# A change to a kernel

A Trainium2 kernel in raw Bass. Each change is traced through the code before it is run; then its result is given, and at the end why.

## The inputs

From the reference program:

~~~python
D_MODEL = 1024
BATCH = 1
SEQ = 256
DEPTH = 2
GRID_W = 64
CTX_LEN = 256
N_MIXERS = 4
Q_BLOCK = 128
ROPE_BASE = 10000.0
EPS = 1e-6
ADA_CHUNKS = 6
RET_HEADS = 4
RET_DK = D_MODEL // RET_HEADS
RET_DV = 2 * RET_DK
RET_CHUNK = 128
DIFF_HEADS = 8
DIFF_DH = D_MODEL // (2 * DIFF_HEADS)
DIFF_DV = 2 * DIFF_DH
NA_HEADS = 16
NA_DH = D_MODEL // NA_HEADS
NA_WIN_H = 8
NA_WIN_W = 16
MLA_HEADS = 16
MLA_Q_RANK = 256
MLA_KV_RANK = 128
MLA_NOPE = 64
MLA_ROPE = 32
MLA_V = 64
MLA_QK = MLA_NOPE + MLA_ROPE
FFN_HIDDEN = -(-8 * D_MODEL // (3 * 256)) * 256
CHUNK = 64
D_FF = 4096
LN_EPS = 1e-5
NORM_EPS = 1e-6
H_A = 4
DK_A = 128
DV_A = 128
CONV_K = 4
A_QK = H_A * DK_A
A_V = H_A * DV_A
H_B = 4
D_B = 128
B_PREV = 8
REL_CLIP = 128
B_W = H_B * D_B
H_C = 8
HKV_C = 2
G_C = H_C // HKV_C
D_C = 64
WINDOW = 128
C_PREV = WINDOW // CHUNK
C_Q = H_C * D_C
C_KV = HKV_C * D_C
N_BRANCH = 3
IN_SPLITS = (A_QK, A_QK, A_V, H_A, H_A, A_V, B_W, B_W, B_W, C_Q, C_KV, C_KV)
D_IN = sum(IN_SPLITS)
def setup_inputs(seed=0):
    out = dict(first_inputs(seed))
    for name, value in second_inputs(seed + 1).items():
        if name != "x":
            out[name + "_2"] = value
    return out
def setup_inputs(seed=0):
    import zlib
    import numpy as np
    out = dict(_drawn_inputs(seed))
    spreads = {}
    factors = {'ret_norm_g': 8.0,
     'diff_q_norm_g': 8.0,
     'diff_k_norm_g': 8.0,
     'diff_lambda': 8.0,
     'diff_subln_g': 25.116,
     'b_in_2': 8.0,
     'a_log_2': 4.779,
     'gdn_norm_g_2': 44.279,
     'rel_bias_2': 29.55,
     'sinks_2': 30.62,
     'b_gate_2': 8.0}
    for name, (base, spread) in spreads.items():
        noise = np.random.default_rng([zlib.crc32(name.encode()), seed]).standard_normal(out[name].shape)
        drawn = base * np.exp(spread * noise) if base else spread * noise
        out[name] = jnp.asarray(drawn.astype(out[name].dtype))
    for name, factor in factors.items():
        out[name] = (out[name] * factor).astype(out[name].dtype)
    return out
~~~

## The kernel

This version passes the check below. Parts that the changes do not touch are left out, as marked.

~~~python
import math
from contextlib import ExitStack
import numpy as np
import concourse.bass as bass
from concourse import mybir
F32 = mybir.dt.float32
F32R = mybir.dt.float32r
ALU = mybir.AluOpType
ACT = mybir.ActivationFunctionType
AX = mybir.AxisListType.X
P = 128
D = 1024
DC = D // P
T = 256
TT = 2 * T
CTX, LAT = slice(0, T), slice(T, TT)
# ... lines 17 to 25 left out
RAW, SPLIT = 4, 2
# ... lines 27 to 42 left out
    for name, tiles, groups in phases:
# ... lines 44 to 55 left out
def build(nc, ws, xt, col1, row1, col2, row2, relb, cst, ret_cst, ret_dist, c64, crow, aw, lnrow, out):
    KB = 1024
    base = -(-nc.sbuf_base // 64) * 64
    def at(name, shape, kb, dtype=F32):
        return nc.alloc_sbuf_tensor_at(name, shape, dtype, offset=base + int(kb * KB) // 32 * 32)
    raw = at("raw", [P, RAW, 16, P], 0)
    w_lo = at("w_lo", [P, RAW, 16, P], 0, F32R)
    w_hi = at("w_hi", [P, SPLIT, 16, P], 32, F32R)
    X = at("X", [P, DC, TT], 48)
    h_hi = at("h_hi", [P, DC, TT], 64, F32R)
    h_lo = at("h_lo", [P, DC, TT], 80, F32R)
    l_hi = at("l_hi", [P, DC, T], 64, F32R)
    l_lo = at("l_lo", [P, DC, T], 72, F32R)
    relB = at("relB", [P, 4, 3 * P], 80)
    rows2 = at("rows2", [P, NROW2], 88)
    bandB = at("bandB", [P, 3 * P], 91)
    bandC = at("bandC", [P, 3 * P], 93)
    cs = at("cs", [P, 6, P], 96)
# ... lines 74 to 81 left out
    lgam = at("lgam", [P, 8], 103.2)
    lam = at("lam", [P, 4], 103.3)
    small = at("small", [P, 16], 103.4)
    softx = at("softx", [P, 2, 16], 103.5)
    rr = at("rr", [P, TT], 104)
    ada_row = at("ada_row", [4, 2, T], 104)
    AR = 106
# ... lines 89 to 104 left out
    y_lo = at("y_lo", [P, 16, TT], AR, F32R)
    gs = at("gs", [P, 2, TT], AR + 84)
# ... lines 107 to 112 stand in the diff
    x_tok = at("x_tok", [P, 2, D], AR + 101.5)
    ln_rows = [at("ln1_rows", [P, 2, D], AR), at("ln2_rows", [P, 2, D], AR + 64)]
    rowsum = at("rowsum", [P, 2, 2], 103.65)
# ... lines 116 to 130 left out
    d_hi = at("d_hi", [P, DC, T], AR + 84, F32R)
    d_lo = at("d_lo", [P, DC, T], AR + 92, F32R)
# ... lines 133 to 140 stand in the diff
    CV = at("CV", [P, 12, T], AR + 48)
    za = at("za", [P, 4, T], AR + 60)
# ... lines 143 to 183 left out
    m_hi = at("m_hi", [P, DC, T], AR + 76, F32R)
    m_lo = at("m_lo", [P, DC, T], AR + 84, F32R)
    with ExitStack() as ctx:
        ps = ctx.enter_context(nc.psum_tensor("ps", [P, 8, 512], F32))
        def sem(name):
            return ctx.enter_context(nc.semaphore(name))
        raw_full = [sem(f"raw_full{s}") for s in range(RAW)]
        (hi_done, lo_done, tile_used, sums_taken, mod_ready, tables_in, params_in, layer_used,
# ... lines 192 to 201 stand in the diff
            "ho_turned", "ho_copied", "ada_taken"))
        (lam_dot, lam_exp, qk_ready, qk_sq, qk_sums, qk_sums_taken, qk_std, drot_ready, drot_taken,
         s_ready, s_max, s_exp, s_prob, s_turned, s_copied, so_ready, so_taken, so_sq, so_sum, so_var,
         so_std) = map(sem, (
            "lam_dot", "lam_exp", "qk_ready", "qk_sq", "qk_sums", "qk_sums_taken", "qk_std", "drot_ready", "drot_taken", "s_ready", "s_max", "s_exp", "s_prob", "s_turned", "s_copied", "so_ready",
            "so_taken", "so_sq", "so_sum", "so_var", "so_std"))
        (kswap_ready, kswap_taken, conv_silu, n_sq, n_sum, n_var, n_std,
         b_s, b_max, b_exp, b_prob, b_turned, b_copied, b_o, b_taken, bias_ready) = map(sem, (
# ... lines 210 to 212 left out
        (g_mid, g_lin, g_exp, g_ln, g_rate, gd_ready, gd_sums, gd_taken, gd_exp, gd_turned,
         gd_diff, gd_decay, gd_kk, inv_ready, inv_p, inv_pc, inv_done, inv_next, uw_ready,
         uw_taken, sc_w, sc_v, sc_s, sc_next, go_sq, go_sum, go_var, go_std, out_done) = map(sem, (
# ... lines 216 to 219 left out
        waits_passed, ada_turned, cond_ready, cols_in, tables_ready, consts_in = map(sem, ("waits_passed", "ada_turned", "cond_ready", "cols_in", "tables_ready", "consts_in"))
        go_copied, block_ready = map(sem, ("go_copied", "block_ready"))
        (kc_in, za_in, conv_qk, conv_v, ba_in, ba_twice, gates_ready, k_taken, v_turned, v_taken) = map(sem, (
            "kc_in", "za_in", "conv_qk", "conv_v", "ba_in", "ba_twice", "gates_ready", "k_taken", "v_turned",
            "v_taken"))
        uu_ready = sem("uu_ready")
        half_done = sem("half_done")
        part_done, x_ready, hi_half, first_hi, sq_added = map(sem, (
            "part_done", "x_ready", "hi_half", "first_hi", "sq_added"))
        y_part, mu_ready, rstd_ready, z_ready, part_mu, s0_ready, z_turned, x_turned, x_copied, rows_in, m_ready = map(sem, (
# ... lines 230 to 242 stand in the diff
            count = total - first if count is None else count
            turns = count // per
            done = 0
            if turns > 1:
                with eng.Fori(0, turns) as i:
                    for u in range(per):
                        body(i, u, n0 + first + u, i * (per // 4) + layer * (NL // 4))
                done = turns * per
            for u in range(done, count):
                body(0, u, n0 + first + u, layer * (NL // 4))
# ... lines 253 to 255 left out
        FFN_IN_ADA = [2, 1] * 11
        FFN_OUT_ADA = [2, 2, 2, 2, 2, 2, 2, 1, 0, 0, 0]
# ... lines 258 to 262 left out
        def group(phase, layer, g):
            return layer * GL + g + PH[phase][1]
        def raw_slot(s):
            return s % RAW
        def pair(phase, g):
# ... lines 268 to 273 stand in the diff
            g += PH[phase][1]
            return 2 * (g % 2) + g // 2 % 2
        @block.sync
        def _(sp):
# ... lines 278 to 286 left out
            sp.wait_ge(block_ready, DC * (NORMS + 1))
            sp.dma_start(out, X[:, :, LAT]).then_inc(out_done, 16)
            sp.wait_ge(out_done, 16)
        @block.gpsimd
        def _(pool):
            pool.dma_start(cs[:], cst[:, 0:768].rearrange("p (a b) -> p a b", b=P)).then_inc(consts_in, 16)
            pool.dma_start(lgam[:], row1[:, 0:8]).then_inc(logit_in, 16)
            pool.wait_ge(tile_used, ADA_FIRST - 1 + SPLIT)
            pool.dma_start(c_rows[:], crow.rearrange("p (a b) -> p a b", b=D)).then_inc(c_rows_in, 16)
            pool.dma_start(dist[:], ret_dist).then_inc(dist_in, 16)
            pool.dma_start(rope_r[:], ret_cst).then_inc(tables_in, 16)
            pool.wait_ge(sums_taken, group("ffn_out0", 0, 2) + 2)
# ... lines 299 to 328 left out
        def _(pe):
            mm = nc.tensor.matmul
            def pass_wait():
                pe.sem_inc(waits_passed)
# ... lines 333 to 340 left out
            def wait_tile(s, turn):
                pe.wait_ge(lo_done, turn * 4 + s + 1)
            def wide(phase, layer, rhs_hi, rhs_lo, width, first=0, count=None, ring=False, blocks=None, early=None):
                if width == T and not ring:
                    pe.wait_ge(sums_taken, group(phase, layer, first + 2))
                    pass_wait()
                def body(i, u, s, turn):
                    wait_tile(s, turn)
                    ahead = 1 if width == TT else -1
                    pe.wait_ge(sums_taken, group(phase, layer, i * 4 + first + u + ahead))
                    b = pair(phase, first + u) if width == TT else bank(phase, first + u)
                    o = [ps[:, b + mi, 0:TT] if width == TT else ps[:, b, mi * T:(mi + 1) * T] for mi in range(2)]
                    if blocks is not None and first + u == 0:
                        for c in range(DC):
                            pe.wait_ge(block_ready, blocks + c + 1)
                            pass_wait()
                            for mi in range(2):
                                ins = product(o[mi], mi * DC + c, s, rhs_hi[:, c, :], rhs_lo[:, c, :],
                                              c == 0 and (mi == 0 or width == TT),
                                              c == DC - 1 and (mi == 1 or width == TT))
                    else:
                        for mi in range(2):
                            if mi and early is not None:
                                early(first + u)
                            for c in range(DC):
# ... lines 366 to 371 stand in the diff
                    pe.wait_ge(sums_taken, group(phase, layer, i * 4 + first + u + (1 if nblk == 4 else -1)))
                    b = pair(phase, first + u) if nblk == 4 else bank(phase, first + u)
                    for kb in range(nblk):
                        o = ps[:, b + kb // 2, (kb % 2) * T:(kb % 2 + 1) * T].rearrange("p (a b) -> p a b", b=P)
                        for c in range(DC):
                            tok = slice(kb * P, kb * P + P)
                            ins = product_rows(o, slice(c, 16, DC), s, x_hi[:, c, tok], x_lo[:, c, tok],
                                               c == 0, c == DC - 1)
                    ins.then_inc(tile_used, 1)
                    if after is not None:
                        after(u)
                tiles(phase, layer, pe, body, first, count, per=4 if after is None else 16)
            def deep(phase, layer, rhs_hi, rhs_lo, width, parts, complete, early=None):
                def body(i, u, s, turn):
                    wait_tile(s, turn)
                    q = u % parts
                    if q == 0:
                        pe.wait_ge(sums_taken, group(phase, layer, u // parts + 1))
                    if u == parts - 1:
                        pe.wait_ge(operand_ready, complete)
                        pass_wait()
                    b = pair(phase, u // parts)
                    for mi in range(2):
                        if mi and early is not None:
                            early(u)
                        for c in range(DC):
                            ins = product(ps[:, b + mi, 0:width], mi * DC + c, s, rhs_hi[:, q * DC + c, :],
                                          rhs_lo[:, q * DC + c, :], q == 0 and c == 0, q == parts - 1 and c == DC - 1)
                    ins.then_inc(tile_used, 1)
                tiles(phase, layer, pe, body, per=4 * parts)
            def ffn_out(phase, cols, number, after=None):
                width = cols.stop - cols.start
                pe.wait_ge(sums_taken, group(phase, 0, 2))
                def body(first):
                    def run(i, u, s, turn):
                        wait_tile(s, turn)
                        for ci in range(2):
                            blk = bass.ds(i * 8 + 2 * (u + first) + ci, 1)
                            for m in range(DC):
                                ins = product(ps[:, m, 0:width], ci * DC + m, s, hid_hi[:, blk, cols], hid_lo[:, blk, cols],
                                              first == 0 and ci == 0, False)
                        ins.then_inc(tile_used, 1)
                    return run
# ... lines 415 to 427 left out
            def squares(q, cols, some, sq, bank_=5):
                width = cols.stop - cols.start
                for c in some:
                    pe.wait_ge(sq_ready, q * DC + c + 1)
                    pass_wait()
                    ins = mm(ps[:, bank_, 0:width], ones, sq[:, c, 0:width], start=c == 0, stop=c == DC - 1)
                if c == DC - 1:
                    ins.then_inc(square_sum, 1)
            def added_squares(q, width, sq, number):
# ... lines 437 to 443 stand in the diff
                    ready(u)
                    if u < total - 1:
                        order = [(ci, tb, cg) for ci in range(2) for tb in range(2) for cg in range(2)]
                    else:
# ... lines 448 to 454 stand in the diff
                        if u == total - 1 and ci == 1 and (tb, cg) != (1, 1):
                            ins.then_inc(y_part, 1)
                    ins.then_inc(tile_used, 1)
                tiles(phase, layer, pe, body, per=16)
# ... lines 459 to 473 stand in the diff
                for c in range(DC):
                    nc.tensor.transpose(ps[:, 4 + 2 * (c % 2), (c // 2) * P:(c // 2 + 1) * P], x_tok[:, 0, c * P:c * P + P], ident)
                for c in (0, 2, 4, 6, 1, 3, 5, 7):
                    if c < 2:
                        pe.wait_ge(z_ready, n * 3 + 2 + c)
                        pass_wait()
# ... lines 480 to 497 left out
            def ada_rows_raw(t, bank_):
                pe.wait_ge(raw_full[raw_slot(t)], 16 * (t // RAW + 1))
# ... lines 500 to 533 left out
            def ret_scores(h, part):
# ... lines 535 to 538 left out
                for kb in range(3 * part, 3 * part + 3):
                    own, cols = (kb, LAT) if kb < 4 else (kb - 4, CTX)
# ... lines 541 to 775 left out
            for t in (2, 3):
# ... lines 777 to 780 left out
                        ins = product(ps[:, t, mi * T:(mi + 1) * T], mi * DC + c, s, d_hi[:, c, :], d_lo[:, c, :],
                                      c == 0, c == DC - 1)
# ... lines 783 to 805 stand in the diff
                have(2)
                wide("w_in", layer, l_hi, l_lo, T, 4, 8, ring=True)
                values("w_in", layer, l_hi, l_lo, 2, 12, 2)
                wide("w_in", layer, l_hi, l_lo, T, 14, 2, ring=True)
                def key_value(i, u, s, turn):
                    wait_tile(s, turn)
                    pe.wait_ge(sums_taken, group("w_in", layer, 15))
# ... lines 813 to 822 left out
                def rates(i, u, s, turn):
                    wait_tile(s, turn)
                    pe.wait_ge(sums_taken, group("w_in", layer, 16))
# ... lines 826 to 1038 left out
                pass_wait()
# ... lines 1040 to 1043 left out
                def branch(i, u, s, turn):
                    wait_tile(s, turn)
                    for half in range(2):
                        g = 2 * (u + 4) + half
                        pe.wait_ge(sums_taken, group("w_br", layer, g + 1))
# ... lines 1049 to 1054 left out
                have(3)
                tiles("w_br", layer, pe, branch, 4, 2)
# ... lines 1057 to 1067 stand in the diff
        def _(act):
            fn = nc.scalar.activation
            def split_hi(s, turn):
                act.wait_ge(raw_full[raw_slot(s)], turn * 16 + 16 * (s // 4 + 1))
                act.wait_ge(tile_used, turn * 4 + s + 1)
                nc.scalar.copy(w_hi[:, s % SPLIT], raw[:, raw_slot(s)]).then_inc(hi_done, 1)
# ... lines 1074 to 1081 left out
            def next_hi(q, s, turn, half):
                if half == 0:
                    act.wait_ge(raw_full[raw_slot(s)], turn * 16 + 16 * (s // 4 + 1))
# ... lines 1085 to 1087 left out
            def squares(q, cols, some, sq):
                for c in some:
                    fn(sq[:, c, 0:cols.stop - cols.start], X[:, c, cols], ACT.Square).then_inc(sq_ready, 1)
            def scales(q, cols, gains, hi, sq=None):
                for c in range(DC):
                    act.wait_ge(scaled, q * DC + c + 1)
# ... lines 1094 to 1110 left out
            def layer_norm(n, phase, layer, j):
# ... lines 1112 to 1134 left out
                def high(c):
                    if c % 2 == 0:
                        act.wait_ge(x_even, n * 3 + c // 2)
                    nc.scalar.copy(l_hi[:, c, :], X[:, c, LAT]).then_inc(normed, 1)
# ... lines 1139 to 1150 left out
            def ada_gains(layer, which, parts):
                def of(c):
                    return [(part, (mod[:, layer, 8 * (which + 1) + c, j:j + 1], mod[:, layer, 8 * which + c, j:j + 1]))
                            for part, j in parts]
# ... lines 1155 to 1170 stand in the diff
               ).then_inc(silu_c_ready, 1)
            def ada_hi(t, used, count):
                act.wait_ge(raw_full[raw_slot(t)], 16 * (t // RAW + 1))
                if used:
                    act.wait_ge(tile_used, used + SPLIT)
                nc.scalar.copy(w_hi[:, t % SPLIT], raw[:, raw_slot(t)]).then_inc(hi_done, count)
# ... lines 1177 to 1180 left out
            for c in range(DC):
                fn(SQ[:, c, :], X[:, c, :], ACT.Square).then_inc(sq_ready, 1)
            ada_hi(4, 3, 1)
            ada_hi(5, 4, 1)
            act.wait_ge(square_sum, 1)
            fn(root0[:], ps[:, 5, :], ACT.Ln, scale=1.0 / D, bias=eps_col[:, 0:1])
            act.drain()
            fn(root0[:], root0[:], ACT.Exp, scale=-0.5).then_inc(std_ready, 1)
            ada_hi(7, 6, 2)
            ada_hi(8, 5, 1)
            act.wait_ge(mod_scaled, 1)
            act.wait_ge(mod_ready, ADA_FIRST)
            for c in range(DC):
                act.wait_ge(scaled, c + 1)
# ... lines 1195 to 1198 left out
                else:
                    act.drain()
                    nc.scalar.copy(h_hi[:, c, :], SQ[:, c, :]).then_inc(normed, 2)
# ... lines 1202 to 1204 left out
            def next_aT(many):
                for _ in range(many):
                    n = next(aT_count)
                    if n >= 2:
                        act.wait_ge(aT_used, n - 1)
                    act.dma_start(aT[:, n % 2], aw[n]).then_inc(aT_full[n % 2], 16)
            act.wait_ge(c_rows_in, 16)
# ... lines 1212 to 1221 stand in the diff
                    next_aT(plan[u + 1])
                return body
            def ret_decays(i, u, s, turn):
                split_hi(s + SPLIT, turn)
                next_aT(RET_QKV_ADA[u + 1] if u else 0)
                h = u // 2
                if u == 1:
                    act.wait_ge(lgam_ready, 1)
                    act.wait_ge(dist_in, 16)
                if u % 2 == 1:
                    if h:
                        act.wait_ge(decays_ready, h)
                    for d in range(2):
                        fn(expd[:, d], dist[:, d], ACT.Exp, scale=lgam[:, 4 * d + h:4 * d + h + 1]
                           ).then_inc(decays_exp, 1)
# ... lines 1237 to 1363 left out
            act.wait_ge(sums_taken, group("diff_out", 0, 3) + 2)
            squares(3, LAT, range(6), SQ_LAT)
            last = PH["diff_out"][0] + 3 + SPLIT
            next_hi(3, last, 0, 0)
            act.wait_ge(sums_taken, group("diff_out", 0, 4) + 2)
            squares(3, LAT, range(6, DC), SQ_LAT)
            next_hi(3, last, 0, 1)
# ... lines 1371 to 1387 stand in the diff
                act.wait_ge(params_in, layer * 48 + 48)
                layer_norm(layer * 3, "ff1_out", layer, 0)
                def in_split(i, u, s, turn):
                    if u == 15:
                        n = s + SPLIT
                        act.wait_ge(raw_full[raw_slot(n)], turn * 16 + 16 * (n // 4 + 1))
                        act.wait_ge(tile_used, turn * 4 + n + 1)
                        nc.scalar.copy(w_hi[:, n % SPLIT, 0:DC, 0:8], raw[:, raw_slot(n), 0:DC, 0:8]).then_inc(hi_done, 1)
                    else:
                        split_hi(s + SPLIT, turn)
                    if u == 9:
                        act.wait_ge(za_in, layer + 1)
                        fn(za[:], za[:], ACT.Silu).then_inc(za_ready, 1)
# ... lines 1401 to 1405 left out
                    elif u == 16:
                        act.wait_ge(conv_v, layer + 1)
                        fn(CV[:, 8:12], CV[:, 8:12], ACT.Silu).then_inc(conv_silu, 1)
# ... lines 1409 to 1413 left out
                def gate_out(k, function):
# ... lines 1415 to 1418 left out
                    for mi in range(2):
                        blk = (2 * k + 8 + mi) % 24
# ... lines 1421 to 1438 left out
                for r in range(8):
                    act.wait_ge(b_max, layer * 8 + r + 1)
                    sx = sxb[:, r % 2]
                    for qb, own in ((0, slice(0, P)), (1, slice(P, 3 * P))):
                        for a in range(1 if r < 4 else 2):
                            n = 2 * qb + a
                            t = TT2[:, r % 2, a, own]
                            ins = fn(t, t, ACT.Exp, bias=sx[:, 4 + n:5 + n], scale=1.0 if r < 4 else 0.125,
                                     accum_out=sx[:, 8 + n:9 + n])
# ... lines 1448 to 1469 left out
                fn(gsuf[:], gsuf[:], ACT.Exp).then_inc(gd_exp, 1)
# ... lines 1471 to 1473 left out
                fn(DT[:], DT[:], ACT.Exp).then_inc(gd_decay, 1)
# ... lines 1475 to 1491 left out
                only_split("w_br", layer, 4)
# ... lines 1493 to 1499 stand in the diff
                layer_norm(layer * 3 + 2, "ff2_out", layer, 2)
        @block.vector
        def _(dve):
            tt, ts, stt, copy = (nc.vector.tensor_tensor, nc.vector.tensor_scalar, nc.vector.scalar_tensor_tensor,
                                 nc.vector.tensor_copy)
            def split_lo(s, turn):
                dve.wait_ge(hi_done, turn * 4 + s + 1)
                tt(w_lo[:, raw_slot(s)], raw[:, raw_slot(s)], w_hi[:, s % SPLIT].bitcast(F32), ALU.subtract
                   ).then_inc(lo_done, 1)
            aT_count = iter(range(len(ADA_HALVES)))
            def ada_halves(many):
                for _ in range(many):
# ... lines 1512 to 1518 left out
                    stt(aT[:, n % 2], aT[:, n % 2], 1.0, c_rows[:, 1], ALU.mult, ALU.mult,
                        accum_out=mod[:, l, b, 1:2]).then_inc(aT_used, 1)
# ... lines 1521 to 1529 left out
            def each(phase, layer, take, first=0, count=None, per=4, split_first=False, ada=None):
                def body(i, u, s, turn):
                    if split_first:
                        split_lo(s + SPLIT, turn)
                    dve.wait_ge(tile_used, turn * 4 + s + 1 + SPLIT)
                    take(i, u)
                    if not split_first:
                        split_lo(s + SPLIT, turn)
                    if ada is not None:
                        ada_halves(ada[u])
                tiles(phase, layer, dve, body, first, count, per if ada is None else 32)
            def halves(hi, lo, src):
                copy(hi, src)
                dve.drain()
                return tt(lo, src, hi.bitcast(F32), ALU.subtract)
            def next_lo(q, s, half, own=None, own_hi=None):
# ... lines 1546 to 1549 left out
                own, own_hi = (raw_slot(s), s % SPLIT) if own is None else (own, own_hi)
# ... lines 1551 to 1554 left out
            def lo_part(q, c, lo, hi, v):
                dve.wait_ge(normed, q * DC + c + 1)
                tt(lo[:, c, :], v, hi[:, c, :].bitcast(F32), ALU.subtract).then_inc(block_ready, 1)
            def norm(q, cols, hi, lo, sq, then=None):
                width = cols.stop - cols.start
                dve.wait_ge(std_ready, q + 1)
                for c in range(DC + 2):
                    if c < DC:
                        tt(sq[:, c, 0:width], X[:, c, cols], rr[:, 0:width], ALU.mult).then_inc(scaled, 1)
# ... lines 1564 to 1566 left out
                copy(small[:, 15:16], small[:, 14:15]).then_inc(operand_ready, 1)
            def add_squares(q, width, sq):
                dve.wait_ge(sq_ready, q * DC + 6)
                tt(sq[:, 0:2, 0:width], sq[:, 0:2, 0:width], sq[:, 2:4, 0:width], ALU.add)
                dve.drain()
                tt(sq[:, 0:2, 0:width], sq[:, 0:2, 0:width], sq[:, 4:6, 0:width], ALU.add)
                dve.drain()
                tt(sq[:, 0, 0:width], sq[:, 0, 0:width], sq[:, 1, 0:width], ALU.add).then_inc(sq_added, 1)
            def layer_norm(n, phase, layer, j, factor):
# ... lines 1576 to 1582 stand in the diff
                    ts(negmu[:, tb:tb + 1], rowsum[:, tb, 0:1], rowsum[:, tb, 1:2], -1.0 / D, ALU.add, ALU.mult
                       ).then_inc(mu_ready, 1)
                def weights_lo(s, count, half):
                    next_lo(3 + 2 * n + count, s + turn * 4, half, raw_slot(s), s % SPLIT)
# ... lines 1587 to 1596 left out
                ts(lnt[:, 0:1], rowsum[:, 1, 0:1], -2.0 / D, None, ALU.mult).then_inc(part_mu, 1)
# ... lines 1598 to 1602 left out
                ts(x_tok[:, 0], x_tok[:, 0], negmu[:, 0:1], inv_std[:, 0:1], ALU.add, ALU.mult).then_inc(z_ready, 1)
# ... lines 1604 to 1645 left out
                copy(small[:, 15:16], small[:, 14:15]).then_inc(operand_ready, 1)
            def own_rows(j, layer, tb):
                if tb == 0:
                    dve.wait_ge(rows_in, layer * 32 + 16 * j + 16)
                x = x_tok[:, tb]
                tt(x, x, ln_rows[j][:, 0], ALU.mult)
                dve.drain()
# ... lines 1653 to 1669 stand in the diff
            dve.sem_inc(sums_taken, 2)
            dve.sem_inc(layer_used, 1)
            nc.vector.memset(small[:], 0.0)
# ... lines 1673 to 1678 left out
            halves(cond4[:, :, 0:2], cond4[:, :, 2:4], silu_c[:]).then_inc(cond_ready, 1)
# ... lines 1680 to 1689 left out
            def one_more(*chunks):
# ... lines 1691 to 1693 left out
                ins.then_inc(mod_scaled, 1)
# ... lines 1695 to 1708 left out
            for t in range(ADA_FIRST):
# ... lines 1710 to 1722 left out
                elif t == 6:
                    dve.wait_ge(x_in, 16)
                    dve.wait_ge(std_ready, 1)
# ... lines 1726 to 1735 left out
            for c in range(2, DC):
                first_parts(c)
                if c == 5:
                    split_lo(ADA_FIRST + 1, 0)
            dve.drain()
# ... lines 1741 to 1750 stand in the diff
            dve.drain()
            tt(rr[:, 8:16], rr[:, 8:16], small[:, 0:8], ALU.mult)
            dve.drain()
            tt(small[:, 8:16], small[:, 8:16], rr[:, 8:16], ALU.mult)
            dve.drain()
            stt(lgam[:], lgam[:], 0.0, small[:, 8:16], ALU.min, ALU.subtract).then_inc(lgam_ready, 1)
            def take_qk(i, u):
                b = pair("ret_qkv", u)
                copy(QK[:, bass.ds(i * 8 + 2 * u, 2), :], ps[:, b:b + 2, :]).then_inc(sums_taken, 1)
            def make_decays(h):
                dve.wait_ge(dist_in, 16)
                dve.wait_ge(decays_exp, 2 * h + 2)
                tt(expd[:, :, 2:4], expd[:, :, 2:4], dist[:, 2:4, 2:4], ALU.mult)
                dve.drain()
                tt(DM[:, h], expd[:, 0], expd[:, 1], ALU.add).then_inc(decays_ready, 1)
# ... lines 1766 to 1813 left out
            def take_g(i, u):
                dve.wait_ge(silu_ready, i * 4 + u + 1)
                for mi in range(2):
                    blk = i * 8 + 2 * u + mi
                    own = i * 4 + 2 * (u // 2) + 8 * (u % 2) + mi
# ... lines 1819 to 2002 left out
            each("diff_out", 0, take_diff_out, 0, 3, per=8)
# ... lines 2004 to 2006 left out
            take_diff_out(0, 3)
# ... lines 2008 to 2014 stand in the diff
            ffn_out("ffn_out1", 1, 1, lat)
            for c in range(5, DC):
                first_lo(c)
            split_lo(PH["ffn_out1"][0] + 10 + SPLIT, 0)
            dve.drain()
            copy(small[:, 15:16], small[:, 14:15]).then_inc(operand_ready, 1)
            for layer in range(LAYERS2):
# ... lines 2022 to 2028 stand in the diff
                def conv_step(st):
                    for tap in (0, 1) if st % 2 == 0 else (2, 3):
                        for blk in (st - st % 2, st - st % 2 + 1):
                            w = cols2[:, C_CONV + tap * 12 + blk:C_CONV + tap * 12 + blk + 1]
                            x = QKVp[:, blk, tap:tap + T]
# ... lines 2034 to 2118 left out
                def soft_max(r):
# ... lines 2120 to 2135 left out
                    else:
                        top, low, far = (sx[:, i:i + 4].rearrange("p (q h) -> p q h", h=2) for i in (0, 4, 16))
# ... lines 2138 to 2164 left out
                def two_rates():
                    dve.wait_ge(ba_twice, layer + 1)
                    for hp, half in enumerate(HALVES):
                        own = ps[half, 3, 0:32].rearrange("p (n h) -> p h n", h=8)
# ... lines 2169 to 2351 left out
                halves(o_hi[:, 0:4, :], o_lo[:, 0:4, :], oA[:]).then_inc(operand_ready, 1)
# ... lines 2353 to 2355 left out
                def last_branch(i, u):
# ... lines 2357 to 2365 left out
                    if u == 1:
                        dve.drain()
                        copy(small[:, 15:16], small[:, 14:15]).then_inc(operand_ready, 1)
                tiles("w_br", layer, dve, lambda i, u, s, turn: (last_branch(i, u), split_lo(s + SPLIT, turn)), 4, 2)
                tiles("w_out", layer, dve, lambda i, u, s, turn: split_lo(s + SPLIT, turn), 0, 2)
                layer_norm(layer * 3 + 1, "w_out", layer, 1, 1.0 / ALPHA)
# ... lines 2372 to 2379 stand in the diff
def blocks1024(w):
    return w.reshape(8, P, -1, 2, P).transpose(2, 1, 3, 0, 4).reshape(-1, P, 16, P)
# ... lines 2382 to 2444 left out
def kernel(**inp):
# ... lines 2446 to 2449 left out
    ada = blocks1024(a["ada_w"][0])
# ... lines 2451 to 2460 left out
    for l in range(LAYERS2):
        for k in ("1", "2"):
            if k == "2":
                w = a["w_in_2"][l]
                small = np.zeros((D, 2 * P), f32)
# ... lines 2466 to 2517 left out
~~~

## The check

Each version is built for the chip and then run in the instruction-level simulator with its race detector on. The run must end, and the outputs must be finite and agree with the reference within bounds. A version can fail by a data race, a semaphore race, a deadlock, NaN or inf, wrong values, a read of memory that it has not written, or a refusal by the build. The simulator fills memory that was never written with NaN and refuses most reads of bytes that still belong to an earlier tile.

## Change 1, to the kernel above

~~~diff
--- before.py
+++ after.py
@@ -107,6 +107,8 @@
     gp = at("gp", [P, 2, TT], AR + 88)
     hid_hi = at("hid_hi", [P, FFN_B, TT], AR, F32R)
     hid_lo = at("hid_lo", [P, FFN_B, TT], AR + 44, F32R)
+    h_both = at("h_both", [P, 2, DC, TT], 64, F32R)
+    l_both = at("l_both", [P, 2, DC, T], 64, F32R)
     fs = at("fs", [P, 2, TT], AR + 88)
     c_rows = at("c_rows", [P, 2, D], AR + 101)
     aT = at("aT", [P, 2, D], AR + 92)
@@ -133,8 +135,8 @@
     lamv = at("lamv", [P, 4, 64], AR + 100)
     fh_hi = at("fh_hi", [P, FF_B, T], AR, F32R)
     fh_lo = at("fh_lo", [P, FF_B, T], AR + 32, F32R)
-    gs2 = at("gs2", [P, 2, T], AR + 88)
-    gp2 = at("gp2", [P, 2, T], AR + 92)
+    ag = at("ag", [P, 2, 2, T], AR + 88)
+    low_part = at("low_part", [P, 2, 2, T], AR + 92)
     gate = at("gate", [P, 24, T], AR)
     o_hi = at("o_hi", [P, 12, T], AR + 24, F32R)
     o_lo = at("o_lo", [P, 12, T], AR + 36, F32R)
@@ -192,10 +194,10 @@
          x_in, silu_c_ready, operand_ready, silu_ready) = map(sem, (
             "hi_done", "lo_done", "tile_used", "sums_taken", "mod_ready", "tables_in", "params_in",
             "layer_used", "x_in", "silu_c_ready", "operand_ready", "silu_ready"))
-        (sq_ready, square_sum, std_ready, scaled, normed, lgam_exp, lgam_one,
-         lgam_ln, decays_exp, decays_ready, lgam_ready) = map(sem, (
+        (sq_ready, square_sum, std_ready, scaled, normed, lgam_linear, lgam_curve,
+         decays_exp, decays_ready, lgam_ready) = map(sem, (
             "sq_ready", "square_sum", "std_ready", "scaled", "normed",
-            "lgam_exp", "lgam_one", "lgam_ln", "decays_exp", "decays_ready", "lgam_ready"))
+            "lgam_linear", "lgam_curve", "decays_exp", "decays_ready", "lgam_ready"))
         (rot_ready, rot_taken, att_ready, att_decayed, ho_ready, ho_var, ho_std, ho_normed, ho_turned, ho_copied,
          ada_taken) = map(sem, (
             "rot_ready", "rot_taken", "att_ready", "att_decayed", "ho_ready", "ho_var", "ho_std", "ho_normed",
@@ -230,13 +232,14 @@
             "y_part", "mu_ready", "rstd_ready", "z_ready", "part_mu", "s0_ready", "z_turned", "x_turned", "x_copied", "rows_in",
             "m_ready"))
         x_even = sem("x_even")
+        low_ready, halves_added = sem("low_ready"), sem("halves_added")
         shifted = sem("shifted")
         unit_done = sem("unit_done")
         d_ready = sem("d_ready")
         aT_full = [sem(f"aT_full{n}") for n in range(2)]
         aT_used, c_rows_in, c_rows_ready = map(sem, ("aT_used", "c_rows_in", "c_rows_ready"))
-        (logit_in, dist_in, lam_in, band_in, mod_scaled, lgam_abs, za_ready) = map(sem, (
-            "logit_in", "dist_in", "lam_in", "band_in", "mod_scaled", "lgam_abs", "za_ready"))
+        (logit_in, dist_in, lam_in, band_in, mod_scaled, za_ready) = map(sem, (
+            "logit_in", "dist_in", "lam_in", "band_in", "mod_scaled", "za_ready"))
         block = ctx.enter_context(nc.Block())
         def tiles(phase, layer, eng, body, first=0, count=None, per=4):
             n0, _, total = PH[phase]
@@ -268,6 +271,8 @@
             return 2 * ((PH[phase][1] + g) % 2)
         HALVES = [slice(0, 64), slice(64, P)]
         BESIDE_HEADS = [10] * 4 + [14] * 4 + [8] * 2
+        def ring(u):
+            return 2 * (u % 4)
         def low_bank(phase, g):
             return (g + PH[phase][1]) % 2
         def bank(phase, g):
@@ -366,6 +371,23 @@
                                 ins = product(o[mi], mi * DC + c, s, rhs_hi[:, c, :], rhs_lo[:, c, :], c == 0, c == DC - 1)
                     ins.then_inc(tile_used, 1)
                 tiles(phase, layer, pe, body, first, count, per=4 if early is None else 16)
+            def wide_both(phase, layer, rhs, first=0, count=None, blocks=None):
+                def body(i, u, s, turn):
+                    wait_tile(s, turn)
+                    pe.wait_ge(sums_taken, group(phase, layer, i * 4 + first + u - 1))
+                    for n in range(2 * DC):
+                        c, mi = (n // 2, n % 2) if blocks is not None else (n % DC, n // DC)
+                        if blocks is not None and mi == 0:
+                            pe.wait_ge(block_ready, blocks + c + 1)
+                            pass_wait()
+                        o, blk = ps[:, ring(first + u) + mi, :], mi * DC + c
+                        mm(o.rearrange("p (a b) -> p a b", b=T), w_hi[:, s % SPLIT, blk], rhs[:, :, c, :], start=c == 0, stop=False)
+                        ins = mm(o[:, 0:T], w_lo[:, raw_slot(s), blk], rhs[:, 0, c, :], start=False, stop=c == DC - 1)
+                    ins.then_inc(tile_used, 1)
+                if blocks is not None:
+                    pe.wait_ge(sums_taken, group(phase, layer, first + 2))
+                    pass_wait()
+                tiles(phase, layer, pe, body, first, count)
             def values(phase, layer, x_hi, x_lo, nblk, first, count, after=None):
                 def body(i, u, s, turn):
                     wait_tile(s, turn)
@@ -437,7 +459,7 @@
                 pe.wait_ge(sq_added, number)
                 pass_wait()
                 mm(ps[:, 5, 0:width], ones, sq[:, 0, 0:width], start=True, stop=False)
-            def rows_out(phase, layer, x_hi, x_lo, ready):
+            def rows_out(phase, layer, x_hi, x_lo, ready, low):
                 total = PH[phase][2]
                 def body(i, u, s, turn):
                     wait_tile(s, turn)
@@ -448,7 +470,7 @@
                         order = [(ci, tb, cg) for tb in range(2) for cg in range(2) for ci in range(2)]
                     for ci, tb, cg in order:
                         tok = slice(tb * P, tb * P + P)
-                        o = ps[:, 4 + tb + 2 * cg, :].rearrange("p (a b) -> p a b", b=P)
+                        o = ps[:, low + tb + 2 * cg, :].rearrange("p (a b) -> p a b", b=P)
                         k = 2 * u + ci
                         ins = product_rows(o, slice(8 * ci + 4 * cg, 8 * ci + 4 * cg + 4), s, x_hi[:, k, tok], x_lo[:, k, tok],
                                            k == 0, k == 2 * total - 1)
@@ -459,15 +481,12 @@
             def ff_out(phase, in_phase, layer, complete):
                 def ready(u):
                     if u == 0:
-                        pe.wait_ge(x_copied, layer + 1)
-                        pass_wait()
-                    elif u == 14:
                         pe.wait_ge(sums_taken, group(in_phase, layer, 30) + 2)
                         pass_wait()
                     elif u == 15:
                         pe.wait_ge(operand_ready, complete)
                         pass_wait()
-                rows_out(phase, layer, fh_hi, fh_lo, ready)
+                rows_out(phase, layer, fh_hi, fh_lo, ready, 0)
             def turned_norm(n):
                 pe.wait_ge(z_ready, n * 3 + 1)
                 pass_wait()
@@ -783,23 +802,28 @@
                 ins.then_inc(tile_used, 1)
             added_squares(3, T, SQ_LAT, 2)
             squares(3, LAT, range(6, DC), SQ_LAT)
-            wide("ffn_in1", 0, h_hi[:, :, LAT], h_lo[:, :, LAT], T, 0, 4, blocks=3 * DC)
+            wide_both("ffn_in1", 0, h_both[:, :, :, LAT], 0, 1, blocks=3 * DC)
             pe.wait_ge(operand_ready, 7)
-            wide("ffn_in1", 0, h_hi[:, :, LAT], h_lo[:, :, LAT], T, 4, ring=True)
+            wide_both("ffn_in1", 0, h_both[:, :, :, LAT], 1, 1)
+            wide_both("ffn_in1", 0, h_both[:, :, :, LAT], 2)
             pe.wait_ge(operand_ready, 8)
             ffn_out("ffn_out1", slice(0, T), 1)
             for layer in range(LAYERS2):
                 def have(k):
                     pe.wait_ge(operand_ready, layer * 7 + 9 + k)
                     pass_wait()
-                wide("ff1_in", layer, l_hi, l_lo, T, 0, 4, blocks=layer * 3 * DC + 4 * DC)
-                have(0)
+                wide_both("ff1_in", layer, l_both, 0, 1, blocks=layer * 3 * DC + 4 * DC)
                 for tb in range(2):
                     for c in range(DC):
                         tok = slice(T + tb * P, T + tb * P + P)
                         ins = nc.tensor.transpose(ps[:, 4 + 2 * tb + c // 4, (c % 4) * P:(c % 4 + 1) * P], X[:, c, tok], ident)
                 ins.then_inc(x_turned, 1)
-                wide("ff1_in", layer, l_hi, l_lo, T, 4, ring=True)
+                have(0)
+                wide_both("ff1_in", layer, l_both, 1, 1)
+                pe.wait_ge(x_copied, layer + 1)
+                pass_wait()
+                wide_both("ff1_in", layer, l_both, 2, 2)
+                wide_both("ff1_in", layer, l_both, 4)
                 ff_out("ff1_out", "ff1_in", layer, layer * 7 + 10)
                 turned_norm(layer * 3)
                 wide("w_in", layer, l_hi, l_lo, T, 0, 4, blocks=layer * 3 * DC + 5 * DC)
@@ -1057,11 +1081,12 @@
                 def merged(u):
                     pe.wait_ge(m_ready, layer * 4 + u + 1)
                     pass_wait()
-                rows_out("w_out", layer, m_hi, m_lo, merged)
+                rows_out("w_out", layer, m_hi, m_lo, merged, 4)
                 turned_norm(layer * 3 + 1)
-                wide("ff2_in", layer, l_hi, l_lo, T, 0, 4, blocks=layer * 3 * DC + 6 * DC)
+                wide_both("ff2_in", layer, l_both, 0, 1, blocks=layer * 3 * DC + 6 * DC)
                 have(5)
-                wide("ff2_in", layer, l_hi, l_lo, T, 4, ring=True)
+                wide_both("ff2_in", layer, l_both, 1, 3)
+                wide_both("ff2_in", layer, l_both, 4)
                 ff_out("ff2_out", "ff2_in", layer, layer * 7 + 15)
                 turned_norm(layer * 3 + 2)
         @block.scalar
@@ -1155,16 +1180,20 @@
                 return of
             def swiglu(phase, layer, dst, width, number, first=0, count=None):
                 def body(i, u, s, turn):
-                    if width == T:
-                        split_hi(s + SPLIT, turn)
-                    b = pair(phase, u) if width == TT else bank(phase, u)
+                    b = pair(phase, u)
                     act.wait_ge(tile_used, turn * 4 + s + 1 + SPLIT)
                     act.wait_ge(sums_taken, group(phase, layer, i * 4 + first + u + 1))
                     fn(dst[:, u % 2, 0:width], ps[:, b, 0:width], ACT.Silu).then_inc(silu_ready, 1)
-                    if width == TT:
-                        split_hi(s + SPLIT, turn)
-                        next_aT((FFN_IN_ADA + FFN_OUT_ADA)[u + 1])
-                tiles(phase, layer, act, body, first, count, per=4 if width == T else 32)
+                    split_hi(s + SPLIT, turn)
+                    next_aT((FFN_IN_ADA + FFN_OUT_ADA)[u + 1])
+                def body_both(i, u, s, turn):
+                    b, own = ring(first + u), (first + u) % 2
+                    act.wait_ge(tile_used, turn * 4 + s + 1 + SPLIT)
+                    nc.scalar.copy(low_part[:, own], ps[:, b:b + 2, T:TT]).then_inc(low_ready, 1)
+                    split_hi(s + SPLIT, turn)
+                    act.wait_ge(halves_added, layer * 64 + i * 4 + first + u + number - 30 + 1)
+                    fn(ag[:, (first + u) % 2, 0], ag[:, (first + u) % 2, 0], ACT.Silu).then_inc(silu_ready, 1)
+                tiles(phase, layer, act, body if width == TT else body_both, first, count, per=4 if width == T else 32)
             both = [(CTX, 0), (LAT, 1)]
             act.wait_ge(cols_in, 16)
             fn(silu_c[:], cols1[:, C_COND:C_COND + 16].rearrange("p (a b) -> p a b", b=2), ACT.Silu
@@ -1212,10 +1241,10 @@
             fn(c_rows[:], c_rows[:], ACT.Silu).then_inc(c_rows_ready, 1)
             logs_and_exps()
             next_aT(2)
-            act.wait_ge(lgam_abs, 1)
-            fn(small[:, 0:8], small[:, 0:8], ACT.Exp).then_inc(lgam_exp, 1)
-            act.wait_ge(lgam_one, 1)
-            fn(small[:, 8:16], rr[:, 0:8], ACT.Ln).then_inc(lgam_ln, 1)
+            act.wait_ge(lgam_linear, 1)
+            fn(small[:, 0:8], small[:, 0:8], ACT.Exp).then_inc(lgam_curve, 1)
+            act.wait_ge(lgam_linear, 2)
+            fn(small[:, 8:16], rr[:, 0:8], ACT.Ln).then_inc(lgam_curve, 1)
             def split_ada(phase, plan):
                 def body(i, u, s, turn):
                     split_hi(s + SPLIT, turn)
@@ -1371,17 +1400,18 @@
             rms_root(3, T)
             act.wait_ge(mod_scaled, 4)
             scales(3, LAT, ada_gains(1, 3, [(slice(0, T), 1)]), h_hi[:, :, LAT], SQ_LAT)
-            swiglu("ffn_in1", 0, fs, T, 30)
+            swiglu("ffn_in1", 0, None, T, 30)
             only_split("ffn_out1", 0, 0, 10)
             for c in range(DC):
                 act.wait_ge(x_ready, DC + c + 1)
                 nc.scalar.copy(l_hi[:, c, :], X[:, c, LAT]).then_inc(first_hi, 1)
             only_split("ffn_out1", 0, 10, 1)
             for layer in range(LAYERS2):
-                swiglu("ff1_in", layer, gs2, T, 52, 0, 4)
+                swiglu("ff1_in", layer, None, T, 52, 0, 1)
                 act.wait_ge(x_turned, layer + 1)
                 nc.scalar.copy(x_tok[:].rearrange("p a (b c) -> p (a b) c", b=2), ps[:, 4:8, :]).then_inc(x_copied, 1)
-                swiglu("ff1_in", layer, gs2, T, 52, 4)
+                swiglu("ff1_in", layer, None, T, 52, 1, 3)
+                swiglu("ff1_in", layer, None, T, 52, 4)
                 logs_and_exps()
                 only_split("ff1_out", layer, 0, 14, per=16)
                 split_halves("ff1_out", layer)
@@ -1493,7 +1523,7 @@
                 only_split("w_out", layer, 0, 2)
                 split_halves("w_out", layer)
                 layer_norm(layer * 3 + 1, "w_out", layer, 1)
-                swiglu("ff2_in", layer, gs2, T, 84)
+                swiglu("ff2_in", layer, None, T, 84)
                 logs_and_exps()
                 only_split("ff2_out", layer, 0, 14, per=16)
                 split_halves("ff2_out", layer)
@@ -1576,7 +1606,7 @@
                 last, turn = PH[phase][0] + PH[phase][2] - 1, layer * (NL // 4)
                 def add(tb, cg):
                     x = x_tok[:, tb, cg * 512:cg * 512 + 512]
-                    stt(x, ps[:, 4 + tb + 2 * cg, :], factor, x, ALU.mult, ALU.add, accum_out=rowsum[:, tb, cg:cg + 1]
+                    stt(x, ps[:, (4 if phase == "w_out" else 0) + tb + 2 * cg, :], factor, x, ALU.mult, ALU.add, accum_out=rowsum[:, tb, cg:cg + 1]
                         ).then_inc(sums_taken, 1)
                 def mean(tb):
                     dve.drain()
@@ -1653,17 +1683,30 @@
                 tt(x, x, ln_rows[j][:, 1], ALU.add)
             def swiglu(phase, layer, gates, prods, hi, lo, width, number, ada=None, first=0, count=None, after=None):
                 def take(i, u):
-                    b = pair(phase, u) if width == TT else bank(phase, u)
-                    up = ps[:, b + 1, 0:TT] if width == TT else ps[:, b, T:TT]
+                    b = pair(phase, u)
+                    up = ps[:, b + 1, 0:TT]
                     dve.wait_ge(silu_ready, layer * 64 + i * 4 + first + u + number + 1)
                     tt(prods[:, u % 2, 0:width], gates[:, u % 2, 0:width], up, ALU.mult)
                     dve.drain()
                     blk = bass.ds(i * 4 + first + u, 1)
                     halves(hi[:, blk, 0:width], lo[:, blk, 0:width], prods[:, u % 2:u % 2 + 1, 0:width]
                            ).then_inc(sums_taken, 1)
+                def body_both(i, u, s, turn):
+                    b, own = ring(first + u), (first + u) % 2
+                    dve.wait_ge(low_ready, layer * 64 + i * 4 + first + u + number - 30 + 1)
+                    tt(ag[:, own], ps[:, b:b + 2, 0:T], low_part[:, own], ALU.add).then_inc(halves_added, 1)
+                    split_lo(s + SPLIT, turn)
+                    dve.wait_ge(silu_ready, layer * 64 + i * 4 + first + u + number + 1)
+                    tt(ag[:, own, 1], ag[:, own, 0], ag[:, own, 1], ALU.mult)
+                    dve.drain()
+                    blk = bass.ds(i * 4 + first + u, 1)
+                    halves(hi[:, blk, 0:T], lo[:, blk, 0:T], ag[:, own, 1:2]).then_inc(sums_taken, 1)
                     if after is not None:
                         after(u)
-                each(phase, layer, take, first, count, split_first=width == T, ada=ada)
+                if width == TT:
+                    each(phase, layer, take, first, count, ada=ada)
+                else:
+                    tiles(phase, layer, dve, body_both, first, count)
                 if count is None:
                     dve.drain()
                     copy(small[:, 15:16], small[:, 14:15]).then_inc(operand_ready, 1)
@@ -1741,10 +1784,10 @@
             copy(small[:, 15:16], small[:, 14:15]).then_inc(operand_ready, 1)
             dve.drain()
             dve.wait_ge(logit_in, 16)
-            stt(small[:, 0:8], lgam[:], -1.0, lgam[:], ALU.mult, ALU.min).then_inc(lgam_abs, 1)
-            dve.wait_ge(lgam_exp, 1)
-            ts(rr[:, 0:8], small[:, 0:8], 1.0, None, ALU.add).then_inc(lgam_one, 1)
-            dve.wait_ge(lgam_ln, 1)
+            stt(small[:, 0:8], lgam[:], -1.0, lgam[:], ALU.mult, ALU.min).then_inc(lgam_linear, 1)
+            dve.wait_ge(lgam_curve, 1)
+            ts(rr[:, 0:8], small[:, 0:8], 1.0, None, ALU.add).then_inc(lgam_linear, 1)
+            dve.wait_ge(lgam_curve, 2)
             ts(rr[:, 8:16], rr[:, 0:8], -1.0, 1e-30, ALU.add, ALU.max)
             dve.drain()
             nc.vector.reciprocal(rr[:, 8:16], rr[:, 8:16])
@@ -2008,7 +2051,7 @@
             next_lo(3, last + SPLIT, 0)
             next_lo(3, last + SPLIT, 1)
             norm(3, LAT, h_hi[:, :, LAT], h_lo[:, :, LAT], SQ_LAT)
-            swiglu("ffn_in1", 0, fs, fs, hid_hi, hid_lo, T, 30)
+            swiglu("ffn_in1", 0, None, None, hid_hi, hid_lo, T, 30)
             def first_lo(c):
                 dve.wait_ge(first_hi, c + 1)
                 tt(l_lo[:, c, :], X[:, c, LAT], l_hi[:, c, :].bitcast(F32), ALU.subtract).then_inc(block_ready, 1)
@@ -2022,7 +2065,7 @@
                 def ff_out(phase, n, j):
                     tiles(phase, layer, dve, lambda i, u, s, turn: split_lo(s + SPLIT, turn), 0, 14, per=16)
                     layer_norm(layer * 3 + n, phase, layer, j, 0.5 / ALPHA)
-                swiglu("ff1_in", layer, gs2, gp2, fh_hi, fh_lo, T, 52)
+                swiglu("ff1_in", layer, None, None, fh_hi, fh_lo, T, 52)
                 dve.wait_ge(x_copied, layer + 1)
                 dve.wait_ge(params_in, layer * 48 + 48)
                 ff_out("ff1_out", 0, 0)
@@ -2372,8 +2415,8 @@
                 def own_after(u):
                     if u in (1, 3):
                         own_rows(1, layer, u // 2)
-                swiglu("ff2_in", layer, gs2, gp2, fh_hi, fh_lo, T, 84, None, 0, 4, own_after)
-                swiglu("ff2_in", layer, gs2, gp2, fh_hi, fh_lo, T, 84, None, 4)
+                swiglu("ff2_in", layer, None, None, fh_hi, fh_lo, T, 84, None, 0, 4, own_after)
+                swiglu("ff2_in", layer, None, None, fh_hi, fh_lo, T, 84, None, 4)
                 ff_out("ff2_out", 2, 2)
                 dve.drain()
                 copy(small[:, 15:16], small[:, 14:15]).then_inc(layer_used, 1)
~~~

### Trace

1. Hunks in order.
   - New views `h_both`, `l_both` at 64. `gs2`/`gp2` (2 KiB each) become `ag`, `low_part` (4 KiB each) at AR+88 and AR+92.
   - `lgam_exp/one/ln/abs` become `lgam_linear/curve`. New `low_ready`, `halves_added`.
   - `ring(u)=2*(u%4)` and PE `wide_both`.
   - `rows_out` takes a base bank; `ff_out` uses 0 and its waits change.
   - `ffn_in1`, `ff1_in` and `ff2_in` go to `wide_both`; transposes and `have(0)` swap, and the `x_copied` wait moves.
   - ACT `swiglu` gets `body_both`; calls are split 1/3/rest.
   - DVE: `add` bank base, `body_both`, lgam waits, call arguments.

2. Addresses. `h_both` has 2·8·512·4 = 32 KiB, 64..96: index 0 is `h_hi` (64), index 1 `h_lo` (80). `l_both` is 16 KiB: `l_hi` 64, `l_lo` 72. Both match, so the existing hi copies and lo subtractions write the bytes read. `block_ready` comes from the lo subtraction, which follows the completed hi copy, so it covers both halves.

3. Does `low_part` (AR+92..96) or the larger `ag` (AR+88..92) hit live data? `hid_lo` ends at AR+88 (22 blocks × 2 KiB = 44 from AR+44); `fh_lo` ends at AR+64; `ln_rows[1]` is AR+64..72; `x_tok` starts at AR+101.5. `aT` at AR+92 must be dead, since `d_lo` occupies it in diff_out. `d_lo`, `d_hi` and `m_lo` are last read by PE; ACT writes `low_part` after `tile_used` of the first tile of the next phase, and DVE writes `ag` after `low_ready`. Other buffers in left-out lines cannot be checked.

4. Arithmetic of `wide_both`. Bank o: w_hi times (hi | lo) fills 512 columns, then w_lo times hi is added to columns 0:256. The sum of the two halves is the former three-product result. `start` at c==0 is one clear per bank, with mi in separate banks, so interleaving c and mi in the `blocks` order clears nothing of another group. Columns T:TT never see `stop`; the Trainium skill's page on PSUM says last_mm has no observable effect, and the old blocks branch also stopped only in its second half. Output is 512 fp32, exactly one bank.

5. Ring depth. `dve.sem_inc(sums_taken, 2)` gives an offset of 2. Group g waits for G+g-1, so g-3 groups of the phase are taken, i.e. 0..g-4. g=4 reuses banks 0,1 and needs group 0 taken: 4-3 = 1. g=31 needs 28 taken, giving groups 0..27, slot 3 of group 27. The first tile additionally waits G+2, so every earlier phase's group is taken. Closed.

6. Loops. ffn_in1 has 22 tiles: PE 1, 1, then 20 = 5 turns of 4; ACT and DVE 5 turns plus u=20,21 with i=0. ff: PE 1,1,2,28 or 1,3,28 (7 turns); ACT 1,3,28 or 32; DVE 32 or 4 and 28. `ring(first+u)` and parity are invariant under i·4. Tile 21: ring 2, banks 2,3 on all three engines. PE in its last turn: first+u = 5 and 5%4 = 1, also banks 2,3.

7. Counts. `low_ready` and `halves_added` wait at number-30+index+1: ffn_in1 1..22, ff1_in 23..54, ff2_in 55..86, layer 1 adds 64: 87 onwards. Each tile increments each once, 22 + 64 per layer. They match. `silu_ready` keeps one per tile.

8. One tile: can ACT and DVE collide in a bank? ACT waits `tile_used`, copies `ps[b:b+2, T:TT]`, and increments `low_ready`; DVE waits for it before reading `ps[b:b+2, 0:T]`. Same banks, but ordered. PE and ACT then stand at other ring slots. DVE has a single PSUM input, the other being SBUF.

9. SBUF hazards. ACT's silu follows `halves_added`; DVE's product follows `silu_ready`; a drain precedes `halves`. DVE's own `ag[own,1]` read is after its add completed, since ACT's silu depended on it. ACT rewrites `low_part[own]` two tiles on, after waiting for `halves_added` of this tile. `ag[own]` is rewritten by DVE two tiles on, behind the next tile's drain, which covers its own reads, and after ACT's silu, whose completion DVE awaited. The removed ACT wait on `sums_taken` protected `gs2` (`fs` in ffn_in1), which these phases no longer write.

10. Weight slots. `split_hi(s+SPLIT)` needs `tile_used` ≥ s+3, the value ACT has already waited for. DVE's `split_lo(s+2)` comes after its add and before the silu wait; ACT issues split_hi before waiting for `halves_added`, so no cycle arises. ACT reuses a w_hi slot only after the tile that needed `lo_done`.

11. ff1_in handoff. PE tile 0 uses banks 0,1 and has waited for all eight blocks; the transposes then write banks 4..7. Could X be unready, now that `have(0)` comes later? In layer 0 each block's `x_ready` leads to `first_hi` and `block_ready`; in layer 1 `normed` and `x_even` lead to it for blocks 1 to 7, and DVE's own drain for block 0. All eight are awaited. Tile 1 writes banks 2,3; tiles 2,3 write 4..7 only after `x_copied`.
    Deadlock? ACT finishes tile 0 with DVE's help, then waits `x_turned`, which PE supplies before `have(0)`. `have(0)` for layer 0 is 9, incremented by DVE before its loop; the count per layer of 7 is unchanged. PE tile 1 already has its weights. ACT then supplies `x_copied`. Closed.

12. ff_out in banks 0..3. At u==0 the wait is G+32, thus groups 0..29 taken: 28 in banks 0,1 and 29 in 2,3 are free, and blocks 0..29 of `fh` are written, enough for u ≤ 14 (k ≤ 29). Groups 30 and 31 sit in banks 4..7 untouched; u==15 waits `operand_ready`. PE's tile-0 weights come from DVE's split at group 30, which needs only tile 30 from PE. `turned_norm` then uses the upper banks after group 31 is taken. DVE `add` reads base 0 except for "w_out", matching `rows_out` calls 0,0,4.

13. ff2_in: banks 0,1 run with blocks while turned blocks are still read from the upper banks; 2..7 follow after all blocks and `have(5)`. ffn_in1: squares in bank 5 were read before `std_ready`, which leads to the blocks. ffn_out1 waits for all groups.

14. lgam: DVE linear 1, ACT curve 1, DVE linear 2, ACT curve 2, with waits 1,1,2,2. Each semaphore has one incrementing engine in strict alternation. For TT, both `body` versions keep their former order.

15. Weighing: no printed line leaves a hazard. The riskiest new accesses are the `ff_out` writes to banks 0..3, closed by `group(in_phase, layer, 30) + 2`, and the transposes ahead of `have(0)`, closed by `block_ready`. The remaining doubt lies in unseen buffers near AR+90..96. The forecast is a pass.

Verdict before the run: it passes the check (chance of passing: 85 in 100).

### Result

The version read memory that it had not written, or went out of bounds.

~~~text
RuntimeError: Attempt to read data for sbuf tensor h_both_96 (id: 53) accessed memory that's potentially conflicting with
  - h_hi_53 (line 60, 
~~~

## Trying a fix

The cut message reports a read through `h_both_96 (id: 53)` of bytes that conflict with `h_hi_53`. Its line 60 is the `return nc.alloc_sbuf_tensor_at` line inside `at`. The suffixes 96 and 53 are not offsets. Change 1 added `h_both` as a separate allocation at 64, over `h_hi` (64) and `h_lo` (80). `scales` and `norm` still write `h_hi` and `h_lo`; `wide_both` then reads `h_both`. Step 2 matched the addresses but not the owning tensor, and the simulator refuses the read. `l_both` repeats the slip over `l_hi` and `l_lo`. Writers and readers must share one allocation, so the four old names have to become slices of the two new tensors. Doing this at the definitions covers left-out uses too and keeps the single wide operand.

~~~diff
--- before.py
+++ after.py
@@ -63,8 +63,8 @@
     w_hi = at("w_hi", [P, SPLIT, 16, P], 32, F32R)
     X = at("X", [P, DC, TT], 48)
-    h_hi = at("h_hi", [P, DC, TT], 64, F32R)
-    h_lo = at("h_lo", [P, DC, TT], 80, F32R)
-    l_hi = at("l_hi", [P, DC, T], 64, F32R)
-    l_lo = at("l_lo", [P, DC, T], 72, F32R)
+    h_both = at("h_both", [P, 2, DC, TT], 64, F32R)
+    l_both = at("l_both", [P, 2, DC, T], 64, F32R)
+    h_hi, h_lo = h_both[:, 0], h_both[:, 1]
+    l_hi, l_lo = l_both[:, 0], l_both[:, 1]
     relB = at("relB", [P, 4, 3 * P], 80)
     rows2 = at("rows2", [P, NROW2], 88)
@@ -108,6 +108,4 @@
     hid_hi = at("hid_hi", [P, FFN_B, TT], AR, F32R)
     hid_lo = at("hid_lo", [P, FFN_B, TT], AR + 44, F32R)
-    h_both = at("h_both", [P, 2, DC, TT], 64, F32R)
-    l_both = at("l_both", [P, 2, DC, T], 64, F32R)
     fs = at("fs", [P, 2, TT], AR + 88)
     c_rows = at("c_rows", [P, 2, D], AR + 101)
~~~

Every write through `h_hi`, `h_lo`, `l_hi` or `l_lo` now belongs to the tensor that `wide_both` reads, at the same bytes, so the refusal should go in all three phases. No semaphore count or space total changes. Printed uses only slice these names, and the kernel already slices views again. The risks are a left-out use that needs a tensor rather than a view, and a later fault behind this first read; the ordering argument of the trace makes a pass likely. Chance of passing: 77 in 100.

The patched version passed the check.

The run confirms that the refused read is gone and that no second fault hid behind it in the check; the patched version was not run on a chip. The patch quiets the check: the addresses, instructions and waits are those of the failing version, and nothing of the change is given up. The refusal of `l_both` was never seen alone. "Printed uses only slice these names" is false: `wide("w_in", layer, l_hi, l_lo, T, 4, 8, ring=True)` passes them whole, and `wide` slices them only in its own body.

## Why change 1 failed

The deciding rule is the check's own: it refuses most reads of bytes that still belong to an earlier tile, a matmul operand's among them, and it tells owners apart by tensor, even at equal addresses. Before the change `wide` took `h_hi` and `h_lo`, or `l_hi` and `l_lo`, so each operand was read under the name that wrote it.

By the code, a chip would read the same addresses with the same values after the `block_ready` waits, so only the checker objects.

The trace in hindsight. Step 2 computed the overlap correctly and concluded "Both match, so the existing hi copies and lo subtractions write the bytes read." It took equal addresses to be enough and did not ask under which name the bytes were written. The printed code showed it: `h_both` and `l_both` have their own `at(...)` calls, no printed line writes through either name, and `wide_both` reads through both. Step 15's "no printed line leaves a hazard" is therefore false for this check; it looked for the risk elsewhere, in bank reuse and the early transposes.

The counts in steps 6 and 7 hold.

To carry over. When a change adds a tensor by fixed offset over existing ones and reads through it, check that the bytes it reads were last written through that same tensor; matching addresses do not satisfy this simulator, while slices of one tensor do.
